# A change to a kernel

A Trainium2 kernel in raw Bass. Each change is traced through the code before it is run; then its result is given, and at the end why.

## The inputs

From the reference program:

~~~python
D_MODEL = 1024
BATCH = 1
SEQ = 256
DEPTH = 2
N_A_LAYERS = max(1, DEPTH // 2)
N_B_LAYERS = DEPTH - N_A_LAYERS
A_HEADS = D_MODEL // 128
A_HEAD_DIM = 64
A_V_DIM = 2 * A_HEAD_DIM
A_QK_WIDTH = A_HEADS * 2 * A_HEAD_DIM
A_V_WIDTH = A_HEADS * A_V_DIM
LAMBDA_INIT_BASE = 0.8
LAMBDA_INIT_AMP = 0.6
LAMBDA_INIT_RATE = 0.3
ROPE_THETA = 500000.0
ROT_DIM = A_HEAD_DIM // 4
B_HEADS = D_MODEL // 64
B_HEAD_DIM = 64
B_WIDTH = B_HEADS * B_HEAD_DIM
D_FF = -(-8 * D_MODEL // (3 * 256)) * 256
Q_BLOCK = 128
EPS = 1e-6
DEPTH_2 = 1
GRID_W = 64
CTX_LEN = 256
N_HEADS_M = 4
D_MLSTM = 1024
HEAD_DIM_M = D_MLSTM // N_HEADS_M
MLSTM_CHUNK = 128
CONV_W = 3
N_GROUPS_S = 4
D_SGU = 1024
GROUP_DIM_S = D_SGU // N_GROUPS_S
SGU_CHUNK = 128
D_FF_2 = 2816
N_MOD = 9
POS_BASE = 10000.0
F_BIAS_LO = 3.0
F_BIAS_HI = 6.0
PROJ_SIZES = (D_MLSTM, D_MLSTM, D_MLSTM, 4 * N_HEADS_M, D_MLSTM, D_SGU, D_SGU, D_MODEL, D_MODEL)
N_STATE_PIECES = 4
D_PROJ = sum(PROJ_SIZES)
def setup_inputs(seed=0):
    out = dict(first_inputs(seed))
    for name, value in second_inputs(seed + 1).items():
        if name != "x":
            out[name + "_2"] = value
    return out
def setup_inputs(seed=0):
    import zlib
    import numpy as np
    out = dict(_drawn_inputs(seed))
    spreads = {}
    factors = {'a_lambda_q2': 28.426,
     'a_subln_g': 2.877,
     'kv_norm_g': 15.724,
     'ffn_post_g': 3.616,
     'ctx_2': 8.0,
     'c_ctx_2': 5.57,
     'b_ada_2': 8.0,
     'g_ffn1_2': 8.0,
     'g_mix_2': 8.0,
     'b_gates_2': 2.862,
     'conv_qk_w_2': 64.0,
     'conv_qk_b_2': 64.0,
     'g_head_2': 64.0,
     'g_sgu_2': 8.0,
     'b_s_2': 8.0,
     'g_ffn2_2': 8.0}
    for name, (base, spread) in spreads.items():
        noise = np.random.default_rng([zlib.crc32(name.encode()), seed]).standard_normal(out[name].shape)
        drawn = base * np.exp(spread * noise) if base else spread * noise
        out[name] = __import__('jax').numpy.asarray(drawn.astype(out[name].dtype))
    for name, factor in factors.items():
        out[name] = (out[name] * factor).astype(out[name].dtype)
    return out
~~~

## The kernel

This version passes the check below. Parts that the changes do not touch are left out, as marked.

~~~python
import numpy as np
import concourse.bass as bass
from concourse import mybir
from contextlib import ExitStack
F32 = mybir.dt.float32
F32R = mybir.dt.float32r
ALU = mybir.AluOpType
ACT = mybir.ActivationFunctionType
AX = mybir.AxisListType.X
P = 128
D = 1024
T = 256
DFF = 2816
NF = DFF // P
NRAW = 5
# ... lines 16 to 24 left out
VEC = {}
# ... lines 26 to 28 left out
    VEC[_n] = (_r, _k)
# ... lines 30 to 34 left out
NV = 232
# ... lines 36 to 69 left out
def positions():
    t = np.arange(T)
    r, col = (t // 64).astype(np.float32), (t % 64).astype(np.float32)
# ... lines 73 to 79 left out
    def up(self, *what):
        self.n += self.by
        self.value[what] = self.n
        return self.sem, self.by
    def at(self, *what):
        return self.sem, self.value[what] if self.known else 1
# ... lines 86 to 88 left out
    def then_inc(self, sem, n):
        return self
NOTHING = Nothing()
class Engine:
    def __init__(self, e=None):
        self.e, self.seen = e, {}
    def wait_ge(self, sem, v):
        if self.seen.get(id(sem), 0) < v:
            self.seen[id(sem)] = v
            if self.e is not None:
                self.e.wait_ge(sem, v)
    def dma(self, dst, src):
        return NOTHING if self.e is None else self.e.dma_start(dst, src)
    def mm(self, o, l, r, start, stop, skip=False):
        return NOTHING if self.e is None else self.e.matmul(o, l, r, start=start, stop=stop, skip_group_check=skip)
    def tr(self, o, i, ident):
        return NOTHING if self.e is None else self.e.transpose(o, i, ident)
    def act(self, o, i, fn, bias=0.0, scale=1.0, acc=None):
        if self.e is None:
            return NOTHING
        if acc is None:
            return self.e.activation(o, i, fn, bias=bias, scale=scale)
        return self.e.activation(o, i, fn, bias=bias, scale=scale, accum_out=acc)
    def tt(self, o, a, b, f):
        return NOTHING if self.e is None else self.e.tensor_tensor(o, a, b, f)
# ... lines 114 to 121 left out
    def dot(self, o, junk, a, b):
        return NOTHING if self.e is None else self.e.tensor_tensor_reduce(junk, a, b, 1.0, 0.0, ALU.mult, ALU.add, o)
# ... lines 124 to 143 left out
def program(nc, I, out):
    ctx = ExitStack()
    with ctx:
        base = (nc.sbuf_base + 63) // 64 * 64
        limit = nc.sbuf_usable_end
        def at(name, shape, off, dt=F32):
            n = 1
            for s in shape[1:]:
                n *= s
            assert off + 4 * n <= limit, (name, off + 4 * n - limit)
            return nc.alloc_sbuf_tensor_at(name, list(shape), dt, offset=off)
# ... lines 155 to 166 left out
        fixed = Region(base)
        RAW = [fixed(f"raw{i}", [P, 2048]) for i in range(NRAW)]
        WH = [fixed(f"wh{i}", [P, 1024], F32R) for i in range(NHL)]
        WL = [at(f"wl{i}", [P, 2048], base + 8192 * i, F32R) for i in range(NRAW)]
        X = fixed("X", [P, 2, D])
        CG = fixed("CG", [P, NV])
        MODS = fixed("MODS", [P, 72, 2])
# ... lines 174 to 178 left out
        fixed.o += 2 * 8 * T * 4 + 256
        AB = fixed("AB", [P, 40])
# ... lines 181 to 192 stand in the diff
        HTH = f_("HTH", [P, NF, T], F32R)
        HTL = f_("HTL", [P, NF, T], F32R)
# ... lines 195 to 200 left out
        VA = a_("VA", [P, 2, D])
# ... lines 202 to 205 left out
        c_ = Region(r1)
# ... lines 207 to 213 left out
        r2 = c_.o
        HCH = c_("HCH", [P, 8, T], F32R)
# ... lines 216 to 221 stand in the diff
        w_ = Region(at0, at0 + 2048)
# ... lines 223 to 227 left out
        LI = k_("LI", [P, 2, 8])
        LF = k_("LF", [P, 2, 8])
# ... lines 230 to 236 stand in the diff
        mkT = m_("mkT", [P, 8, T])
        mk = m_("mk", [P, 2, D])
        mv = m_("mv", [P, 2, 4, 257])
        Hm = m_("Hm", [P, 2, D])
        DE = [m_(f"DE{i}", [P, 4, P]) for i in range(2)]
# ... lines 242 to 244 left out
        NUM = [n_(f"NUM{i}", [P, 257]) for i in range(6)]
# ... lines 246 to 249 left out
        VV = at("VV", [P, 2, D], r2)
# ... lines 251 to 260 left out
        def signal(name, by=1):
# ... lines 262 to 280 stand in the diff
        def col(name, k=0):
            o, _ = VEC[name]
# ... lines 283 to 295 left out
        def hidden_ready(name, h0=0):
# ... lines 297 to 314 left out
        A_TICKS, B_TICKS, U_TICKS, H_TICKS = ticks(4, 3), ticks(8, 3), ticks(4, 2), ticks(4, 3)
# ... lines 316 to 319 left out
        ctx_groups = ((0, 8), (8, 16), (16, 22))
# ... lines 321 to 327 stand in the diff
        cosb = GB[:, 0:T].unsqueeze(1).to_broadcast([P, 2, T])
        sinb = GB[:, T:2 * T].unsqueeze(1).to_broadcast([P, 2, T])
        def const(v):
            return lambda k: v
        def tensor_program(pe):
            free = [(i, ()) for i in range(8)]
            pieces, subs, ready_pieces, ready_subs = [0], [0], [0], [0]
            used, booked = set(), {}
            steps = []
            def take(*key):
                b, frees = free.pop(0)
                for sig, what in frees:
# ... lines 340 to 354 left out
            def look_ahead(depth=2):
                k = ready_pieces[0]
                held = sum(PIECES[j][3] for j in range(pieces[0], min(k, len(PIECES))))
                g = ready_subs[0] + 1 - NHL
                while k < len(PIECES) and not PIECES[k][3]:
                    k += 1
                j = k - NRAW
                loading = j < pieces[0]
                if held < depth and (g < 0 or g in used) and loading:
                    present()
            def rest_half(g):
                j, a, b, _ = SUBS[g]
                return WL[j % NRAW][:, a:b]
            def piece(src, nk, nn, split=True):
                j = pieces[0]
                pieces[0] += 1
                n = nk * nn
                cuts = [] if not split else [(0, n // 2), (n // 2, n)] if n > 1024 else [(0, n)]
                gs = list(range(subs[0], subs[0] + len(cuts)))
                subs[0] += len(cuts)
                if j == len(PIECES):
                    PIECES.append((src, nk, nn, split, gs))
                    SUBS.extend([j, a, b, 0] for a, b in cuts)
                while split and ready_pieces[0] <= j and ready_pieces[0] < len(PIECES):
                    present()
                    own_first[0] = False
                return j, gs
# ... lines 382 to 411 left out
            def moving(key, wt, row, n, kts, o, XH, XL, nk, ready):
                _, gs = piece(wsrc(wt, row + kts[0], len(kts), n, 512), len(kts), 512)
                last = kts[-1] == nk - 1
# ... lines 415 to 418 left out
            def sums(key, gs, order, kts, o, XH, XL, nk, ready):
                per = len(kts) // len(gs)
                last = kts[-1] == nk - 1
# ... lines 422 to 473 left out
            def gate_row(name, half, v, who):
                o = take(name, half)
                pe.wait_ge(*v_out.at("mods", 2 * v + half))
                for z in range(4):
                    c = 8 * v + 4 * half + z
                    m = pe.tr(o[:, z * P:z * P + P], MODS[:, c, who:who + 1].to_broadcast([P, P]), con("id"))
                m.then_inc(*p_small.up(name, half))
                give((name, half), a_out, name, "g", half)
# ... lines 482 to 497 left out
            def gates(name, XH, XL, ready, tm):
# ... lines 499 to 576 left out
            def attention_b(p, phase):
# ... lines 578 to 586 left out
                for hd in (2 * p, 2 * p + 1):
                    S, P_ = SA[2 * hd % 8], SA[2 * hd % 8 + 1]
                    if phase == 1:
                        o = ps("bs", hd)
                        pe.wait_ge(*v_att.at("bm", hd))
# ... lines 592 to 597 left out
                if phase == 2:
# ... lines 599 to 602 left out
                    for hd, a, S, v in pair:
                        pe.wait_ge(*v_att.at("bw", hd))
# ... lines 605 to 614 left out
            def norm_steps(*want):
                look_ahead(3)
                own_first[0] = True
                yield None
                own_first[0] = False
                yield want
            def block1_ffn(layer):
                n = f"f{layer}"
# ... lines 623 to 631 stand in the diff
                    o = [take(n, "tr", kp) for kp in range(4)]
# ... lines 633 to 714 left out
            def spatial():
# ... lines 716 to 722 left out
                pe.wait_ge(*d_bs.at("bs"))
                pe.tr(o[:, 0:4], BSR[:, :], C[0:4, 0:4]).then_inc(*p_small.up("bs"))
                give(("bs4",), v_small, "bs")
                yield
                for t in range(2):
                    for g2 in range(2):
                        o = take("sg", t, g2)
                        pe.wait_ge(*a_small.at("ws"))
# ... lines 731 to 740 left out
            def main():
                yield None
                look_ahead()
                pe.wait_ge(*d_id.at())
                to_halves("h0", blocks_of(OA), lambda t, k: v_norm.at("n0", t))
                yield None
                values = rows("av", wqkv, 2048, head("h0"), tail("h0"), 8, half_ready("h0"), lambda t, n0: (a_out, "av", t, n0))
                tick = iter(A_TICKS)
                for q, step in enumerate(A_STEPS):
# ... lines 750 to 756 left out
                                attention_a(p, phase)
# ... lines 758 to 771 stand in the diff
                for i in range(4):
                    stationary(("bk", i), I["kv_w"], 256 * i, head("hk"), tail("hk"), half_ready("hk"))
                    give(("bk", i), a_out, "bk", i)
                    yield 0
                for q, _ in enumerate(rows("bv", I["kv_w"], 1024, head("hk"), tail("hk"), 8, half_ready("hk"),
                                           lambda t, n0: (a_out, "bv", t, n0))):
# ... lines 778 to 784 stand in the diff
                    if step == "t":
# ... lines 786 to 788 left out
                    else:
                        stationary(("bq", step), I["b_w_q"][0], 256 * step, head("hq"), tail("hq"), half_ready("hq"))
                        give(("bq", step), a_out, "bq", step)
# ... lines 792 to 798 stand in the diff
                to_halves("hm", blocks_of(Hm), normed_ready("nm"), shifted=True)
                yield "gap", 1
# ... lines 801 to 814 left out
                side = rows("vv", win, 5136, head("hm"), tail("hm"), 8, half_ready("hm"), lambda t, n0: (a_out, "vv", t, n0))
# ... lines 816 to 837 left out
                sp = spatial()
# ... lines 839 to 846 left out
                gb = rows("lb", I["w_branch_b_2"][0], 0, head("hb"), tail("hb"), 8, half_ready("hb"),
# ... lines 848 to 868 left out
            def columns(n):
                o = take("col", n)
                pe.wait_ge(*d_cst.at())
                pe.wait_ge(*a_small.at("ada", n))
                for z in range(4):
# ... lines 874 to 880 stand in the diff
                    if half == 1 and n == 16:
                        booked["l", "g", 0] = piece(wsrc(I["w_ffn2_in_2"][0], 0, 8, 0, 256), 8, 256)
# ... lines 883 to 886 left out
                    raw = RAW[j % NRAW][:, :].rearrange("p (k n) -> p k n", k=4)
                    pe.wait_ge(*landed[j % NRAW].at(j))
                    pe.wait_ge(*a_small.at("cT"))
# ... lines 890 to 892 left out
                    m.then_inc(*ada_mm.up(j))
                    look_ahead()
# ... lines 895 to 910 stand in the diff
                yield 0
                for h0, h1 in ctx_groups:
# ... lines 913 to 922 stand in the diff
                    yield from rows(n + "d", I["w_ffn1_out_2"][0], 0, HCH, HCL, h1 - h0, hidden_ready(n, h0),
                                    lambda t, n0: (v_out, n + "d", t, n0), h0)
                yield 0
                to_halves("c2", blocks_of(YC), normed_ready("c2"), shifted=True)
                yield 0
                yield from gates("cg", head("c2"), tail("c2"), half_ready("c2"), FT[0])
                crows = lambda i: FT[i % 2][:, :]
                yield from conv_feats("cc", 1024, head("c2"), tail("c2"), half_ready("c2"), crows)
                to_rows("cc", 3, crows(3))
                yield 0
                yield from rows("cv", win, 2048, head("c2"), tail("c2"), 8, half_ready("c2"), lambda t, n0: (a_out, "cv", t, n0))
                for s in range(2):
                    for tick in U_TICKS:
                        for u, phase in tick:
                            if phase == 1:
                                d = u // 2
# ... lines 939 to 948 stand in the diff
                if own_first[0]:
                    LATE.add(len(steps))
            def ada_columns():
                if ada_open[0]:
                    next(streams["k"])
                    own_ops_first()
# ... lines 955 to 974 stand in the diff
                own_ops_first()
                steps.append("c")
            def filled(n):
# ... lines 978 to 984 stand in the diff
                if own_first[0]:
                    LATE.add(len(steps))
# ... lines 987 to 992 stand in the diff
                        ada_columns()
                if want is None:
                    continue
# ... lines 996 to 1003 stand in the diff
                    for _ in range(want[1]):
                        if own_first[0]:
                            LATE.add(len(steps))
# ... lines 1007 to 1018 stand in the diff
                        HELD.add(len(steps) - 1)
                elif want == 0 or want[0] == "side":
                    zeros += 1
                    rest_steps[0] = max(0, rest_steps[0] - 1)
                    last = until[want[1]] if want != 0 else 0
# ... lines 1024 to 1031 left out
                        if rest_steps[0] == 0:
                            ctx_step()
# ... lines 1034 to 1039 stand in the diff
            def split_due(step):
                while turn[0] < len(SUBS) and SUBS[turn[0]][3] <= step:
# ... lines 1042 to 1046 left out
                    act.wait_ge(*landed[j % NRAW].at(j))
                    act.act(WH[g % NHL][:, 0:b - a], RAW[j % NRAW][:, a:b], ACT.Copy).then_inc(*cast.up(g))
# ... lines 1049 to 1061 left out
            def to_shifted(name, scale, shift, temps):
                for kp in range(4):
                    tm, o = temps[kp % 2], ps(name, "tr", kp)
                    act.wait_ge(*turned.at(name, kp))
                    if kp >= 2:
                        act.wait_ge(*v_half.at(name, kp - 2))
# ... lines 1068 to 1079 left out
            def rows_out(name, dst):
                def evict(t, n0):
                    row_end(name, t, n0)
                    act.act(dst[:, t, n0:n0 + 512], ps(name, t, n0)[:, :], ACT.Copy).then_inc(*a_out.up(name, t, n0))
                return evict
            def value_rows(name, V):
                def evict(t, n0):
                    row_end(name, t, n0)
                    act.act(V[:, t, n0 // 256:n0 // 256 + 2, 0:256],
                            ps(name, t, n0)[:, :].rearrange("p (h d) -> p h d", h=2), ACT.Copy).then_inc(
                        *a_out.up(name, t, n0))
                return evict
            def square_rows(name):
                def evict(t, n0):
                    c = t + n0 // 256
                    row_end(name, t, n0)
                    if n0:
                        act.wait_ge(*a_norm.at(name, "sq", t, 0))
                    act.act(MT[t][:, :], ps(name, t, n0)[:, :], ACT.Square, acc=AB[:, 34 + c:35 + c]).then_inc(
                        *a_norm.up(name, "sq", t, n0))
# ... lines 1100 to 1113 left out
            def gate_row(name, half, G, factor):
                act.wait_ge(*p_small.at(name, half))
                act.act(G[:, 512 * half:512 * half + 512], ps(name, half)[:, :], ACT.Copy, 0.0, factor).then_inc(
                    *a_out.up(name, "g", half))
# ... lines 1118 to 1139 left out
            def gates(name):
# ... lines 1141 to 1182 left out
                        act.act(TA[h % 2][:, 0:384], ps("at", h)[:, 0:384], ACT.Copy).then_inc(*a_att.up("ta", h))
# ... lines 1184 to 1207 left out
                        act.act(S[:, :], ps("bs", hd)[:, 0:384], ACT.Exp).then_inc(*a_att.up("ba", hd))
# ... lines 1209 to 1268 left out
                act.act(WST[:, :, :].rearrange("p g t -> p (g t)"), ps("ws")[:, :], ACT.Copy).then_inc(
                    *a_small.up("ws"))
# ... lines 1271 to 1306 left out
            def main():
# ... lines 1308 to 1319 left out
                values, tick = rows(8, rows_out("av", VA)), iter(A_TICKS)
# ... lines 1321 to 1386 left out
                side = rows(8, rows_out("vv", VV))
# ... lines 1388 to 1414 left out
                sp = spatial()
# ... lines 1416 to 1428 left out
                gb = rows(8, nothing)
# ... lines 1430 to 1446 left out
                act.wait_ge(*g_out.at("ld", "x", 0))
                act.act(YF[:, 0, :], X[:, 0, :], ACT.Square, acc=small(S_MAIN, 1)).then_inc(*a_norm.up("end", "sq", 0))
                yield
                act.wait_ge(*g_out.at("ld", "x", 1))
# ... lines 1451 to 1459 left out
                act.wait_ge(*a_norm.at("end", 1))
# ... lines 1461 to 1473 stand in the diff
                evict(16)
# ... lines 1475 to 1486 stand in the diff
                to_shifted("c1", mod_scale(1), mod_shift(0, 1), FT)
                yield
# ... lines 1489 to 1498 stand in the diff
                    yield from rows(h1 - h0, nothing)
                yield from normed("c2", XC, YC, small(S_CTX, 16), v_out.at("d16d", "x", 1), g_out.at("d16d", "x", 1))
# ... lines 1501 to 1508 left out
                for s in range(2):
                    for tick in U_TICKS:
# ... lines 1511 to 1518 left out
                                    scaled(f"cu{s}", d, scan_tile(s, d), h, cv, FT[h % 2])
# ... lines 1520 to 1526 stand in the diff
                    split_due(i)
# ... lines 1528 to 1532 left out
        def vector_program(dve):
            turn, held_rest = [0], REST_LAST[:1]
            def split_due(step):
                while turn[0] < len(SUBS) and SUBS[turn[0]][3] <= step and turn[0] not in held_rest:
# ... lines 1537 to 1540 left out
                    dve.tt(WL[j % NRAW][:, a:b], RAW[j % NRAW][:, a:b], WH[g % NHL][:, 0:b - a].bitcast(F32),
                           ALU.subtract).then_inc(*rest.up(g))
            def next_after(i):
                i.then_inc(*link.up())
                dve.wait_ge(*link.here())
# ... lines 1546 to 1607 left out
            def gated(name, G, gname, x, temps):
                def evict(t, n0):
                    row_end(name, t, n0)
                    dve.wait_ge(*a_out.at(gname, "g", n0 // 512))
                    if n0:
                        dve.wait_ge(*(v_out.at(name, "x0", t) if (name, t) == ("lo", 1) else g_out.at(name, "x", t)))
                    tm, xs = temps[t][:, :], x[:, t, n0:n0 + 512]
                    dve.tt(tm, ps(name, t, n0)[:, :], G[:, n0:n0 + 512], ALU.mult).then_inc(*v_out.up(name, t, n0))
                    if n0:
                        dve.wait_ge(*v_out.at(name, t, n0))
                        dve.tt(xs, xs, tm, ALU.add).then_inc(*v_out.up(name, "x", t))
# ... lines 1619 to 1642 left out
            def scaled_rows(name, gb, M):
                def evict(t, n0):
                    row_end(name, t, n0)
                    dve.wait_ge(*d_gb.at(gb))
                    dve.wait_ge(*a_norm.at(name, "sq", t, n0))
                    dve.tt(M[:, t, n0:n0 + 512], ps(name, t, n0)[:, :], GB[:, n0:n0 + 512], ALU.mult).then_inc(
                        *v_norm.up(name, "mg", t, n0))
                    if name == "f1d" and n0 == 0:
                        dve.wait_ge(*d_pos.at("pos"))
                        dve.tt(X[:, t, :], X[:, t, :], POS[:, t, :], ALU.add).then_inc(*v_norm.up("pos", t))
                        dve.wait_ge(*v_norm.at("pos", t))
# ... lines 1654 to 1795 left out
                        dve.stt(P_[:, :], ps("bs", hd)[:, 0:384], 0.0, S[:, :], ALU.max, ALU.add).then_inc(
                            *v_att.up("bp", hd))
# ... lines 1798 to 1807 left out
                    dve.ts(SA[2 * hd % 8][:, :].bitcast(I32), ps("bs", hd)[:, 0:384].bitcast(I32), 0x7FFFFFFF,
                           ALU.bitwise_and).then_inc(*v_att.up("b0", hd))
# ... lines 1810 to 1826 left out
            def scan_head(s, h, phase):
                for d in range(2):
                    t = scan_tile(s, d)
                    gb, n4 = GS[:, 5 if d else 10, :], 2 * (h % 3) + d
                    N = NUM[n4]
                    if phase == 0:
                        E = DE[d][:, h, :]
# ... lines 1834 to 1947 left out
            def main():
# ... lines 1949 to 2033 left out
                side = rows(8, nothing)
# ... lines 2035 to 2061 left out
                sp = spatial()
# ... lines 2063 to 2069 left out
                gb = rows(8, branch_b)
# ... lines 2071 to 2082 left out
                evict = gated("lo", GB, "g5", X, MT)
# ... lines 2084 to 2096 left out
                evict = gated("ld", GB, "gl", X, MT)
# ... lines 2098 to 2103 left out
                dve.wait_ge(*d_gf.at("gf"))
# ... lines 2105 to 2116 left out
                dve.wait_ge(*g_out.at("ld", "x", 1))
                dve.stt(YF[:, 1, 0:512], X[:, 1, 0:512], small(S_MAIN + 10, 1), XC[:, 0, 0:512], ALU.mult, ALU.mult
                        ).then_inc(*v_norm.up("end", 1, 0))
            def total_of(n):
                parts = ps("col", n)[:, :].rearrange("p (z g w) -> p z w g", z=4, g=4)[:, :, 0:2, :]
                total = small(S_MOD, 8).rearrange("p (z w) -> p z w", z=4)
                b0 = VEC["b_ada_2"][0] + 4 * n
                if n > 0:
                    dve.wait_ge(*v_out.at("mods", n - 1))
                dve.wait_ge(*ada_mm.at("col", n))
                next_after(dve.red(total, parts, ALU.add))
                dve.wait_ge(*d_vec.at("vec"))
# ... lines 2129 to 2135 stand in the diff
                yield
                yield
                yield
# ... lines 2139 to 2147 stand in the diff
                yield
# ... lines 2149 to 2151 left out
                for h0, h1 in ctx_groups:
                    n = f"d{h0}"
                    if h0 == 16:
                        dve.wait_ge(*d_wg.at("wg"))
# ... lines 2156 to 2165 left out
                dve.wait_ge(*g_out.at("d16d", "x", 1))
# ... lines 2167 to 2175 left out
                for s in range(2):
                    for tick in U_TICKS:
                        for u, phase in tick:
                            if phase == 1:
                                d = u // 2
# ... lines 2181 to 2187 stand in the diff
                    split_due(i)
# ... lines 2189 to 2193 left out
        def gpsimd_program(pool):
# ... lines 2195 to 2203 left out
            def hidden(name, temps, H, L, pairs, h0):
                for c in pairs:
# ... lines 2206 to 2208 left out
                    pool.tt(L[:, k:k + 2, :], two(temps[c % 2][:, :]), H[:, k:k + 2, :].bitcast(F32), ALU.subtract
                            ).then_inc(*g_out.up(name, "hl", c))
                    yield
            def gated(name, x, temps):
                def evict(t, n0):
                    if n0 == 0:
                        xs = x[:, t, 0:512]
                        pool.wait_ge(*v_out.at(name, t, 0))
                        pool.tt(xs, xs, temps[t][:, :], ALU.add).then_inc(*g_out.up(name, "x", t))
                return evict
            def conv_scale():
                for i in range(4):
                    dst = mqT[:, 2 * i:2 * i + 2, :].rearrange("p k t -> p (k t)")
                    pool.wait_ge(*a_out.at("cq", i))
                    pool.ts(dst, dst, 0.0625, ALU.mult).then_inc(*g_out.up("cq", i))
# ... lines 2224 to 2259 left out
            def main():
# ... lines 2261 to 2318 left out
                sp = spatial()
# ... lines 2320 to 2327 left out
                gb = rows(8, nothing)
# ... lines 2329 to 2335 left out
                evict = gated("lo", X, MT)
# ... lines 2337 to 2341 left out
                pool.dma(XC[:, 0, :], I["g_final_2"].partition_broadcast(P)).then_inc(*d_gf.up("gf"))
# ... lines 2343 to 2345 left out
                evict = gated("ld", X, MT)
# ... lines 2347 to 2356 left out
            def ada():
# ... lines 2358 to 2366 stand in the diff
            def context():
                yield
                yield
                for h0, h1 in ctx_groups:
                    n = f"d{h0}"
                    yield from hidden(n, FT, HCH, HCL, range(h0 // 2, h1 // 2), h0)
                    if h0 == 0:
                        for _ in range(2):
                            yield
                    yield from rows(h1 - h0, gated(n + "d", XC, FT))
                yield
                yield
                pool.wait_ge(*v_out.at("d16d", "x", 1))
                pool.mset(cv[:, :, :, 256:257], 1.0)
                pool.mset(MST[:, :], 0.0).then_inc(*g_small.up("mst"))
                for _ in range(6):
                    yield
                for _ in range(4):
                    yield
                yield
                for _ in rows(8, nothing):
                    yield
                for s in range(2):
                    for tick in U_TICKS:
                        yield
# ... lines 2392 to 2398 stand in the diff
            sp.dma(X[:, :, :], I["x"][0].rearrange("(t p) d -> p t d", p=P)).then_inc(*d_x.up("x"))
            for j, (src, nk, nn, split, _) in enumerate(PIECES):
                if j >= NRAW:
# ... lines 2402 to 2407 stand in the diff
                    *landed[j % NRAW].up(j))
                if j == 1:
                    sp.dma(LV[:, :], I["vec"][:, NV:NV + 256]).then_inc(*d_lam.up("lam"))
                    sp.dma(C[:, P:CK], I["cst"][:, P:CK]).then_inc(*d_cst.up())
            for t, q in ((0, 0), (0, 1), (1, 0)):
                z = slice(512 * q, 512 * q + 512)
                sp.wait_ge(*v_norm.at("end", t, q))
                sp.dma(out[0, t * P:t * P + P, z], YF[:, t, z]).then_inc(*d_out.up(t, q))
            sp.wait_ge(d_out.sem, 64)
        for _ in range(2):
# ... lines 2418 to 2441 left out
            gpsimd_program(Engine(eng))
# ... lines 2443 to 2449 stand in the diff
def kernel(**inputs):
# ... lines 2451 to 2455 left out
    arrays, args = {}, {}
    for name in _INS:
        arrays[name] = _np.ascontiguousarray(inputs[name])
# ... lines 2459 to 2464 stand in the diff
        args[name] = nc.dram_tensor(f"in_{name}_dram", a.shape, _mybir.dt.from_np(a.dtype), kind="ExternalInput").ap()
# ... lines 2466 to 2469 left out
~~~

## The check

Each version is built for the chip and then run in the instruction-level simulator with its race detector on. The run must end, and the outputs must be finite and agree with the reference within bounds. A version can fail by a data race, a semaphore race, a deadlock, NaN or inf, wrong values, a read of memory that it has not written, or a refusal by the build. The simulator fills memory that was never written with NaN and refuses most reads of bytes that still belong to an earlier tile.

## Change 1, to the kernel above

~~~diff
--- before.py
+++ after.py
@@ -181,12 +181,12 @@
         C = fixed("C", [P, CK])
         SM = fixed("SM", [P, 208])
         MT = [fixed(f"MT{i}", [P, 512]) for i in range(2)]
+        CBX = at("CBX", [P, D], fixed.o)
         FT = [fixed(f"FT{i}", [P, 512]) for i in range(2)]
-        at0 = fixed.o
-        AT = fixed("AT", [P, 512])
         GB = fixed("GB", [P, D])
         cT = fixed("cT", [P, 8, 32])
         SG = [fixed(f"SG{i}", [P, 512]) for i in range(2)]
+        JUNK = nc.alloc_sbuf_tensor_at("JUNK", [P, D], mybir.dt.bfloat16, offset=fixed.o - 2048)
         r0 = fixed.o
         r1 = r0 + 45 * 1024 + 544
         f_ = Region(r0 + 288, r1)
@@ -216,6 +216,10 @@
         HCL = c_("HCL", [P, 8, T], F32R)
         YC = at("YC", [P, 2, D], r2)
         GC = c_("GC", [P, D])
+        top = c_.o
+        at0 = c_.o
+        AT = c_("AT", [P, 512])
+        CB = at("CB", [P, D], at0)
         k_ = Region(r2)
         ckv = k_("ckv", [P, 2, D])
         cv = k_("cv", [P, 2, 4, 257])
@@ -230,7 +234,7 @@
         GS = k_("GS", [P, 12, 16])
         rT = k_("rT", [8, T])
         MST = k_("MST", [P, 24])
-        assert k_.o <= c_.o
+        assert k_.o <= top
         CS = at("CS", [P, 2, 8, 257], r1)
         m_ = Region(r0, r1)
         mqT = m_("mqT", [P, 8, T])
@@ -262,19 +266,20 @@
             every.append(Signal(ctx.enter_context(nc.semaphore(f"s_{name}")), by))
             return every[-1]
         landed = [signal(f"landed{i}", 16) for i in range(NRAW)]
-        d_x, d_id, d_cst, d_vec, d_lam, d_gb, d_ctx, d_bg, d_wg, d_pos, d_ws, d_bs, d_gf, d_out = (
-            signal(n, 16) for n in ("x", "id", "cst", "vec", "lam", "gb", "ctx", "bg", "wg", "pos", "ws", "bs",
-                                    "gf", "out"))
+        d_x, d_id, d_cst, d_vec, d_lam, d_gb, d_cb, d_cbx, d_ctx, d_bg, d_wg, d_pos, d_ws, d_bs, d_gf, d_out = (
+            signal(n, 16) for n in ("x", "id", "cst", "vec", "lam", "gb", "cb", "cbx", "ctx", "bg", "wg", "pos", "ws",
+                                    "bs", "gf", "out"))
         consumed, tile0, ada_mm, turned, scored, scanned, p_small = (
             signal(n) for n in ("consumed", "tile0", "ada_mm", "turned", "scored", "scanned", "p_small"))
         cast, a_turned, a_out, a_norm, a_att, a_scan, a_small = (
             signal(n) for n in ("cast", "a_turned", "a_out", "a_norm", "a_att", "a_scan", "a_small"))
-        rest, v_half, v_out, v_norm, v_att, v_scan, v_small, link = (
-            signal(n) for n in ("rest", "v_half", "v_out", "v_norm", "v_att", "v_scan", "v_small", "link"))
+        rest, dotted, dotted_x, v_half, v_out, v_norm, v_att, v_scan, v_small, link = (
+            signal(n) for n in ("rest", "dotted", "dotted_x", "v_half", "v_out", "v_norm", "v_att", "v_scan", "v_small", "link"))
         g_out, g_norm, g_att, g_small = (
             signal(n) for n in ("g_out", "g_norm", "g_att", "g_small"))
         PIECES, SUBS, BANK, GROUP, ORDER, LATE, HELD = [], [], {}, {}, [], set(), set()
         CONV_FIRST, REST_LAST = set(), []
+        WIDE = {}
         def con(name):
             o, w = CC[name]
             return C[:, o:o + w]
@@ -321,7 +326,7 @@
         wqkv, win = I["a_w_qkv"][0], I["w_in_2"][0]
         GATE_PE = (9, 15)
         BOTH = (("d0", "g", 0), ("e", "g", 0), ("cq", 0), ("l", "g", 0))
-        ADA_AT = ((7, 14, 20), (8, 15))
+        WIDE_ROUNDS, BOTH_TO = range(4, 16), 10
         SIDE = [0, 1, 0, 0, 0, 0, 0, 1, 1, 0, 0, 0, 0, 0]
         I32 = mybir.dt.int32
         SWAP = list(range(8, 16)) + list(range(8)) + list(range(16, 32))
@@ -623,9 +628,11 @@
                 to_halves(n, blocks_of(YF), normed_ready("n" + n))
                 yield "gap", 1
                 for q, _ in enumerate(hidden(n, I["ffn_w_gate_up"][layer], head(n), tail(n), half_ready(n), range(11))):
-                    yield "ada" if q in ADA_AT[layer] else 0 if layer else ("side", "gates")
+                    wide_due[0] = int(q in (2, 4) or q > 4 and q % 4 < 3) if layer == 0 else 1
+                    yield 0 if layer else ("side", "gates")
                 for q, _ in enumerate(rows(n + "d", I["ffn_w_down"][layer], 0, HTH, HTL, NF, hidden_ready(n))):
-                    yield "ctx" if layer and q == 3 else "ada" if q == 5 else 0
+                    wide_due[0] = int(q < 11) if layer == 0 else int(q < 2)
+                    yield "ctx" if layer and q == 3 else 0
                 yield from norm_steps("gap", 2)
             def block2_ffn(n, w_in, w_out, first):
                 if not first:
@@ -758,14 +765,14 @@
                     else:
                         stationary(("aqk", step), wqkv, 256 * step, head("h0"), tail("h0"), half_ready("h0"))
                         give(("aqk", step), a_out, "aqk", step)
-                    yield ("ada+fill" if q == 15 else "held fill" if q == 16 else "ctx") if q in (14, 15, 16) else None if step == "t" else ("side", "d0")
+                    yield ("fill" if q == 15 else "held fill" if q == 16 else "ctx") if q in (14, 15, 16) else None if step == "t" else ("side", "d0")
                 own_first[0] = False
-                yield "gap+ada", 1
+                yield "gap", 1
                 to_halves("ha", blocks_of(OA), lambda t, k: (a_norm if t else v_norm).at("oa", t, k))
                 yield "gap", 1
                 for q, _ in enumerate(rows("aw", I["a_w_o"][0], 0, head("ha"), tail("ha"), 8, half_ready("ha"))):
                     yield 0
-                yield from norm_steps("gap+ada", 2)
+                yield from norm_steps("gap", 2)
                 yield from block1_ffn(0)
                 to_halves("hk", blocks_of(OA), normed_ready("n1"))
                 yield "gap", 1
@@ -778,7 +785,7 @@
                     yield None
                     own_first[0] = held[0] = q == 2
                 own_first[0] = True
-                yield "ada"
+                yield "fill"
                 own_first[0] = False
                 tick = iter(B_TICKS)
                 for step, then in zip(B_STEPS, B_STEPS[1:] + (0,)):
@@ -792,7 +799,7 @@
                         yield 0
                 yield "gap", 1
                 yield from rows("bw", I["b_w_o"][0], 0, head("ho"), tail("ho"), 8, half_ready("ho"))
-                yield from norm_steps("gap+ada", 2)
+                yield from norm_steps("gap", 2)
                 yield from block1_ffn(1)
                 yield from block2_ffn("e", I["w_ffn1_in_2"][0], I["w_ffn1_out_2"][0], True)
                 yield from norm_steps("gap", 2)
@@ -874,7 +881,7 @@
                     m = pe.tr(o[:, z * P:z * P + P], AT[:, z * P:z * P + P], con("id"))
                 m.then_inc(*ada_mm.up("col", n))
                 give(("col", n), v_out, "mods", n)
-            ada_count, ada_open, own_first, held = [0], [False], [False], [False]
+            ada_count, ada_open, own_first, held, wide_due = [0], [False], [False], [False], [0]
             def products(n):
                 o = take("ada", n)
                 for half in range(2):
@@ -895,16 +902,26 @@
                 GROUP["ada", n] = j
                 give(("ada", n), a_small, "ada", n)
             def ada():
-                for n in range(18):
+                for n in (0, 1, 2, 3, 16, 17):
                     yield from products(n)
                     yield 0
                     if n > 15:
                         columns(n)
                         yield 0
             def ada_turns():
-                for n in range(16):
+                for n in range(4):
                     columns(n)
                     yield 0
+            def wide():
+                yield 0
+                yield 0
+                for n in WIDE_ROUNDS:
+                    for half in range(2):
+                        at = 512 * (n - 4) + 256 * half
+                        WIDE[n, half], _ = piece(I["w_adaT"][at:at + 256, :].rearrange("(z p) k -> p z k", p=P), 2, D,
+                                                 False)
+                        yield 0
+                        yield 0
             def ctx_main():
                 yield 0
                 to_halves("c1", blocks_of(YC), normed_ready("c1"), shifted=True)
@@ -913,10 +930,9 @@
                     n = f"d{h0}"
                     for q, _ in enumerate(hidden(n, I["w_ffn1_in_2"][0], head("c1"), tail("c1"), half_ready("c1"),
                                                  range(h0 // 2, h1 // 2))):
-                        if h0 == 0 and q == 7:
-                            gate_row("gc", 0, 2, 1)
                         yield 0
                     if h0 == 0:
+                        gate_row("gc", 0, 2, 1)
                         yield 0
                         gate_row("gc", 1, 2, 1)
                         yield 0
@@ -939,10 +955,11 @@
                                 for h in (2 * (u % 2), 2 * (u % 2) + 1):
                                     update(f"cu{s}", d, scan_tile(s, d), h, ckv, FT[h % 2])
                         yield 0
-            streams = {"m": main(), "c": ctx_main(), "a": ada(), "k": ada_turns()}
+            streams = {"m": main(), "c": ctx_main(), "a": ada(), "k": ada_turns(), "w": wide()}
             light = {0: 1, 1: 1, 10: 1, 11: 1, 38: 2, 39: 1, **{q: 1 for q in range(40, 46)}, 50: 1,
                      **{q: 1 for q in range(55, 65)}}
-            needs = {1: 4, 8: 5, 10: 6, 28: 10}
+            needs = {1: 4, 10: 5, 11: 6, 12: 10}
+            wide_at = [0]
             until = {"d0": 2, "gates": 12, "conv": 51, "end": 65}
             ctx_at, rest_steps, due = [0], [0], [0]
             def own_ops_first():
@@ -955,20 +972,29 @@
                     steps.append("k")
                     ada_open[0] = False
                     ada_count[0] += 1
+            def wide_steps(n):
+                for _ in range(n):
+                    next(streams["w"])
+                    wide_at[0] += 1
+                    steps.append("w")
+            def rounds_done():
+                return ada_count[0] if ada_count[0] < 4 else 4 + max(0, wide_at[0] - 2) // 4
             def ada_step():
                 ada_columns()
-                if ada_count[0] < 16:
+                if ada_count[0] < 4:
                     next(streams["a"])
                     own_ops_first()
                     steps.append("a")
                     ada_open[0], due[0] = True, int(zeros < 12)
             def ctx_step():
                 at = ctx_at[0]
-                if ada_count[0] + ada_open[0] < needs.get(at, 0):
+                if ada_count[0] + ada_open[0] < min(4, needs.get(at, 0)):
                     ada_step()
                     return
-                if ada_count[0] < needs.get(at, 0):
+                if ada_count[0] < min(4, needs.get(at, 0)):
                     ada_columns()
+                if rounds_done() < needs.get(at, 0):
+                    return
                 ctx_at[0] += 1
                 rest_steps[0] = light.get(at, 0)
                 next(streams["c"])
@@ -978,7 +1004,7 @@
                 goal = pieces[0] + n
                 while pieces[0] < goal and ctx_at[0] < 55 and ctx_at[0] not in light:
                     ctx_step()
-                if pieces[0] < goal:
+                if pieces[0] < goal and ada_count[0] < 4:
                     ada_step()
             zeros = 0
             for want in streams["m"]:
@@ -987,6 +1013,8 @@
                     if held[0]:
                         HELD.add(len(steps))
                 steps.append("m")
+                wide_steps(wide_due[0])
+                wide_due[0] = 0
                 if want == 0 or want is not None and want[0] == "side":
                     due[0] -= 1
                     if due[0] < 0:
@@ -996,8 +1024,6 @@
                 if want == "drain":
                     while ctx_at[0] < 65:
                         ctx_step()
-                elif want == "ada":
-                    ada_step()
                 elif want == "ctx":
                     ctx_step()
                 elif want != 0 and want[0] == "last":
@@ -1007,12 +1033,6 @@
                             HELD.add(len(steps))
                         next(streams["a"])
                         steps.append("a")
-                elif want != 0 and want[0] == "gap+ada":
-                    filled(want[1])
-                    ada_step()
-                elif want == "ada+fill":
-                    ada_step()
-                    filled(1)
                 elif want in ("fill", "held fill"):
                     filled(1)
                     if want != "fill":
@@ -1034,6 +1054,7 @@
                 else:
                     filled(want[1])
             steps.append("m")
+            assert wide_at[0] == 2 + 4 * len(WIDE_ROUNDS), wide_at
             ORDER[:] = steps
         def scalar_program(act):
             turn = [0]
@@ -1461,13 +1482,13 @@
                 act.dma(out[0, P:2 * P, 512:1024], YF[:, 1, 512:1024]).then_inc(*d_out.up(1, 1))
                 yield
             def ada():
-                def evict(n):
+                def evict(n, last=None):
                     act.wait_ge(*ada_mm.at(GROUP.get(("ada", n), 0)))
-                    if n > 0:
-                        act.wait_ge(*ada_mm.at("col", n - 1))
+                    if last is not None:
+                        act.wait_ge(*ada_mm.at("col", last))
                     act.act(AT[:, :], ps("ada", n)[:, :], ACT.Copy).then_inc(*a_small.up("ada", n))
-                for n in range(16):
-                    evict(n)
+                for n in range(4):
+                    evict(n, n - 1 if n else None)
                     yield
                 act.wait_ge(*p_small.at("mg", "z"))
                 act.wait_ge(*v_small.at("mg", "t"))
@@ -1475,12 +1496,22 @@
                 yield
                 yield
                 yield
-                evict(17)
+                evict(17, 16)
                 yield
                 yield
             def ada_turns():
-                for n in range(16):
-                    yield
+                for n in range(4):
+                    yield
+            def wide():
+                yield
+                act.wait_ge(*d_cb.at("cb"))
+                act.act(CB[:, :], CB[:, :], ACT.Silu).then_inc(*a_small.up("cb"))
+                act.wait_ge(*d_cbx.at("cbx"))
+                act.act(CBX[:, :], CBX[:, :], ACT.Silu).then_inc(*a_small.up("cbx"))
+                yield
+                for _ in WIDE_ROUNDS:
+                    for _ in range(4):
+                        yield
             def context():
                 yield from normed("c1", XC, YC, small(S_CTX, 16), d_ctx.at("ctx"))
                 act.wait_ge(*v_norm.at("abc1"))
@@ -1489,10 +1520,9 @@
                 for h0, h1 in ctx_groups:
                     n = f"d{h0}"
                     for q, _ in enumerate(hidden(n, SG[1], FT, HCH, range(h0 // 2, h1 // 2), h0)):
-                        if h0 == 0 and q == 7:
-                            gate_row("gc", 0, GC, 0.5)
                         yield
                     if h0 == 0:
+                        gate_row("gc", 0, GC, 0.5)
                         yield
                         gate_row("gc", 1, GC, 0.5)
                         yield
@@ -1520,7 +1550,7 @@
                         yield
             act.dma(CG[:, :], I["vec"][:, 0:NV]).then_inc(*d_vec.up("vec"))
             act.dma(C[:, 0:P], I["cst"][:, 0:P]).then_inc(*d_id.up())
-            streams = {"m": main(), "c": context(), "a": ada(), "k": ada_turns()}
+            streams = {"m": main(), "c": context(), "a": ada(), "k": ada_turns(), "w": wide()}
             ended = []
             for i, s in enumerate(ORDER):
                 if i not in LATE:
@@ -2129,7 +2159,7 @@
                 dve.tt(MODS[:, 4 * n:4 * n + 4, :], total, CG[:, b0:b0 + 4].unsqueeze(2).to_broadcast([P, 4, 2]),
                        ALU.add).then_inc(*v_out.up("mods", n))
             def ada():
-                for n in range(16):
+                for n in range(4):
                     yield
                 yield
                 total_of(16)
@@ -2139,9 +2169,36 @@
                 total_of(17)
                 yield
             def ada_turns():
-                for n in range(16):
+                for n in range(4):
                     total_of(n)
                     yield
+            def wide():
+                yield
+                yield
+                dve.wait_ge(*a_small.at("cb"))
+                dve.wait_ge(*a_small.at("cbx"))
+                for n in WIDE_ROUNDS:
+                    who = 2 if n < BOTH_TO else 1
+                    for half in range(2):
+                        j = WIDE.get((n, half), 0)
+                        for z in range(2):
+                            q, raw = 4 * n + 2 * half + z, RAW[j % NRAW][:, D * z:D * z + D]
+                            if z == 0:
+                                dve.wait_ge(*landed[j % NRAW].at(j))
+                            if who == 2:
+                                if q > 4 * WIDE_ROUNDS[0]:
+                                    dve.wait_ge(*dotted_x.at(q - 1))
+                                dve.dot(MODS[:, q, 1:2], JUNK[:, :], raw, CBX[:, :]).then_inc(*dotted_x.up(q))
+                            m = dve.dot(MODS[:, q, 0:1], raw, raw, CB[:, :])
+                            if z == 1:
+                                m.then_inc(*dotted.up(j))
+                            if z == 1 and half == 1:
+                                b0 = VEC["b_ada_2"][0] + 4 * n
+                                dve.wait_ge(*dotted.at(j))
+                                dve.tt(MODS[:, 4 * n:4 * n + 4, 0:who], MODS[:, 4 * n:4 * n + 4, 0:who],
+                                       CG[:, b0:b0 + 4].unsqueeze(2).to_broadcast([P, 4, who]), ALU.add).then_inc(
+                                    *v_out.up("mods", n))
+                            yield
             def context():
                 dve.wait_ge(*d_ctx.at("ctx"))
                 normed("c1", XC, YC, S_CTX)
@@ -2181,7 +2238,7 @@
                                 for h in (2 * (u % 2), 2 * (u % 2) + 1):
                                     update(f"cu{s}", d, scan_tile(s, d), h, s == 0)
                         yield
-            streams = {"m": main(), "c": context(), "a": ada(), "k": ada_turns()}
+            streams = {"m": main(), "c": context(), "a": ada(), "k": ada_turns(), "w": wide()}
             ended = []
             for i, s in enumerate(ORDER):
                 if i not in LATE and i not in CONV_FIRST:
@@ -2358,9 +2415,19 @@
                 for n in range(22):
                     yield
             def ada_turns():
-                for n in range(15):
-                    yield
-                pool.wait_ge(*ada_mm.at("col", 15))
+                for n in range(3):
+                    yield
+                pool.wait_ge(*ada_mm.at("col", 3))
+                pool.dma(CB[:, :], I["c_2"][0].partition_broadcast(P)).then_inc(*d_cb.up("cb"))
+                yield
+            def wide():
+                pool.wait_ge(*g_out.at("d0", "hl", 2))
+                pool.wait_ge(*g_out.at("d0", "hl", 3))
+                pool.dma(CBX[:, :], I["c_ctx_2"].partition_broadcast(P)).then_inc(*d_cbx.up("cbx"))
+                yield
+                for _ in range(4 * len(WIDE_ROUNDS)):
+                    yield
+                pool.wait_ge(*v_out.at("mods", 15))
                 pool.dma(BG[:, :], I["b_gates_2"][0].partition_broadcast(P)).then_inc(*d_bg.up("bg"))
                 pool.dma(WG[:, :, :], win[:, 3072:3088].rearrange("(k p) n -> p k n", p=P)).then_inc(*d_wg.up("wg"))
                 yield
@@ -2392,7 +2459,7 @@
             pool.mset(cT[:, :, :], 0.0).then_inc(*g_small.up("cT"))
             pool.wait_ge(*d_x.at("x"))
             pool.dma(GB[:, 0:2 * T], I["cst"][:, CK:CW]).then_inc(*d_gb.up("rot"))
-            streams = {"m": main(), "c": context(), "a": ada(), "k": ada_turns()}
+            streams = {"m": main(), "c": context(), "a": ada(), "k": ada_turns(), "w": wide()}
             ended = [s for s in ORDER if next(streams[s], "end") == "end"]
             assert ended == ["m"], ended
         def sync_program(sp):
@@ -2402,6 +2469,8 @@
                     _, _, _, was_split, gs = PIECES[j - NRAW]
                     if was_split:
                         sp.wait_ge(*consumed.at(gs[-1]))
+                    elif j - NRAW in WIDE.values():
+                        sp.wait_ge(*dotted.at(j - NRAW))
                     else:
                         sp.wait_ge(*ada_mm.at(j - NRAW))
                 sp.dma(RAW[j % NRAW][:, 0:nk * nn].rearrange("p (k n) -> p k n", k=nk), src).then_inc(
@@ -2443,7 +2512,7 @@
 _INS = [
     "x", "a_w_qkv", "a_w_o",
     "kv_w", "b_w_q", "b_w_o", "mix_post_g", "ffn_post_g", "ffn_w_gate_up", "ffn_w_down",
-    "ctx_2", "w_ada_2", "w_ffn1_in_2", "w_ffn1_out_2", "w_in_2",
+    "c_2", "c_ctx_2", "ctx_2", "w_ada_2", "w_ffn1_in_2", "w_ffn1_out_2", "w_in_2",
     "b_gates_2", "g_sgu_2", "w_s_2", "b_s_2", "w_branch_a_2",
     "w_branch_b_2", "w_out_2", "w_ffn2_in_2", "w_ffn2_out_2", "g_final_2",
 ]
@@ -2459,6 +2528,7 @@
     arrays["cst"] = constants()
     arrays["pos"] = positions()
     arrays["vec"] = vectors(inputs)
+    arrays["w_adaT"] = _np.ascontiguousarray(_np.asarray(inputs["w_ada_2"])[0, :, 2048:8192].T)
     ins = {}
     for name, a in arrays.items():
         ins[f"in_{name}_dram"] = a
~~~

### Trace

1. The hunks, in order.
- CBX (4096 bytes) is laid over FT0 and FT1. AT leaves `fixed`. JUNK (bf16, 2048 bytes) is laid over SG[1].
- AT moves to the end of `c_` after GC, and CB (4096 bytes) starts at the same `at0`. The `k_` assert uses `top`.
- New semaphores are d_cb, d_cbx, dotted and dotted_x, and there is a dictionary WIDE.
- Tensor schedule: rounds 4 to 15 leave `ada` for `wide`, the "ada" yields go, `gate_row("gc",0)` moves one step later, and `needs` changes.
- ScalarE: Silu on CB and CBX. VectorE: dots into MODS.
- Pool: loads of CB and CBX, with BG/WG moved to the end of `wide`.
- SP: waits on `dotted` for wide pieces. Host: `w_adaT`, `c_2`, `c_ctx_2`.

2. Does every engine give the same number of `wide` steps? Tensor: 2 + 12·2·2 = 50. ScalarE: 1 + 1 + 48 = 50. VectorE: 2 + 12·2·2 = 50. Pool: 1 + 48 + 1 = 50. The assert wants 2 + 4·12 = 50.
Demand: layer 0 hidden gives q=2, q=4, and 13 of q=5..21 (7, 11, 15 and 19 skipped), so 15 if hidden yields 22 times. Rows give `q < 11`, so 11. That makes 26. Layer 1 gives 22 + 2, for a total of 50. `ada_turns` has 4 yields on each engine. Counts agree.

3. Are indices and values right? Piece (n, half) takes `w_adaT` rows 512(n-4)+256half, which are columns 512n+256half of w_ada after the 2048 offset. With z the chunk is 4n+2half+z = q. First: n=4, q=16, columns 2048..2175. Middle: n=9, half 1, z=1, q=39. Last: n=15, q=63, columns 8064..8191, end 8192. The bias index `b0 = ... + 4 * n` matches `total_of`. Column 0 uses CB from c_2, column 1 CBX from c_ctx_2, and `gate_row(..., 2, 1)` reads column 1. Rounds 4..9 cover v=2..4 for both. For rounds 10 to 15 column 1 is no longer written; no printed reader takes it, and the left-out mod readers cannot be settled.

4. Can the Pool wait on `g_out.at("d0","hl",3)` at wide step 0 come before Pool issues that write? Context calls: 0, 1, hidden 2..9. One side step and the "ctx" yield bring ctx_at to 2. Then "fill", "held fill" give 4, two "gap",1 give 6, norm "gap",2 gives 8, the f0 "gap",1 gives 9, and the step at f0 q=0 gives 10, at one piece per hidden step. Calls 0..9 are therefore queued before f0 q=2, with hl 2 and 3 among them. `needs[1]=4` is checked inside `ctx_step`, so the four old rounds come first. No cycle.

5. CBX over FT: who else touches FT while it lives? Pool's hl subtractions read FT for c=2 and c=3, and both are waited before the DMA. ACT waits d_cbx, and the dots wait a_small. The next printed FT users are d0d rows at ctx 12, and `needs 12: 10` holds them until rounds_done is 10: wide_at = 26 gives 4+24//4 = 10, reached at the end of f0 rows. VectorE, which reads CBX, is also the engine that writes FT in d0d, later on its own queue and behind the `dotted.at(j)` wait of round 9's bias add. Closed.

6. JUNK over SG[1]: context hidden passes `SG[1]` on ScalarE. d0's hidden is complete through hl 3 before CBX loads, and VectorE waits a_small cbx before the first dot. Successive JUNK writes wait `dotted_x.at(q - 1)` for q=17..39; q=16 has no predecessor. d8's SG[1] write comes after d0d in the step order, and its inputs descend from banks and rows that VectorE evicts after the dots. Main's SG use is left out.

7. RAW: the CBX dot reads raw, then the CB dot writes raw in place, a write after a read on one queue. Piece j lands under `landed[j % NRAW].at(j)`; SP refills only after `dotted.at(j - NRAW)`, fired by the z=1 CB dot, the last use. The z=0 dots are earlier on that FIFO queue. The bias add waits `dotted.at(j)` of half 1, so the column results are complete. The Trainium skill warns that a DVE read after write needs a semaphore; this wait supplies it. WIDE is filled by the tensor program, whose ORDER the others need, so the second pass has the real j.

8. CB over AT: Pool waits `ada_mm.at("col", 3)`, the last transpose reading AT before rounds 16 and 17. Silu waits d_cb. WG/BG, if they lie at at0, load after `v_out.at("mods", 15)`, which follows every dot. `evict(16)` drops its col 15 wait, but it follows waits on `mg` results that come after the gates needing WG. Closed.

9. Space: AT leaving `fixed` lowers r1 by 2048, AT in `c_` restores the old end, and CB extends 2048 past it. `at()` asserts the limit; the total cannot be formed from the printed lines. Growth is 2 KiB.

10. Can d16's `dve.wait_ge(*d_wg.at("wg"))` sit ahead of the dots that release Pool's WG load? Calls: d0d 12..15, d8 16..23, d8d 24..27, d16 from 28. After f0 ctx_at is 12; gaps 2+1, the new "fill", the six "fill" yields of the B steps, then 1+2+1 bring it to 26 by f1. The old schedule released WG only after f1 rows q=5 and carried the same gaps plus "ctx" at q=3. The new one releases at q=1, before that "ctx", with one extra fill earlier. Its position is no further than the old one at release. It closes by that comparison, with the left-out lines as residue.

11. Can `ctx_step` spin when it returns on `rounds_done()`? `filled` loops only when ctx_at is not in `light`; 10 and 11 are in `light`, and 12 meets 10 rounds before the post-f0 gap. "drain" comes after all 16. gc rows at calls 10 and 11 ask for rounds 5 and 6, the mods 4 and 5 they wait for. Closed.

12. Operands: the dots read fp32 SBUF from partition 0, with an fp32 [P,1] result. JUNK's bf16 is a discarded product; the accumulator result is fp32 in MODS. Silu is an ACT function in the Trainium skill's list. Four more semaphores are a small growth.

13. Weighing: the riskiest new access is the CBX load over FT, closed by the hl 2 and 3 waits and by `needs 12: 10`. Residues are the space limit, the left-out ctx spreading, and hidden readers of MODS column 1. No fault follows from the printed lines, so a pass is forecast.

Verdict before the run: it passes the check (chance of passing: 70 in 100).

### Result

The version deadlocked.

~~~text
DeadlockException: Deadlock detected!
simulate(): machine quiescent with 59 timeline(s) still parked — deadlock:
  core 0 I-12925: parked on SemWait { wait: SyncWait { sync_type: semaphore, id: 100, ant_name: Some("s_landed0"), wait_mode: sem_ge_imm, wait_value: Some(176), wait_reg: None }, receive_overhead_ns: 8 }
  core 0 I-15252: parked on SemWait { wait: SyncWait { sync_type: semaphore, id: 128, ant_name: Some("s_cast"), wait_mode: sem_ge_imm, wait_value: Some(77), wait_reg: None }, receive_overhead_ns: 7 }
[cut]
~~~

## Why change 1 failed

Another version passed the same check. Against the failing version:

~~~diff
--- before.py
+++ after.py
@@ -337,7 +337,7 @@
         def tensor_program(pe):
             free = [(i, ()) for i in range(8)]
             pieces, subs, ready_pieces, ready_subs = [0], [0], [0], [0]
-            used, booked = set(), {}
+            used, booked, undotted = set(), {}, set()
             steps = []
             def take(*key):
                 b, frees = free.pop(0)
@@ -364,7 +364,7 @@
                 while k < len(PIECES) and not PIECES[k][3]:
                     k += 1
                 j = k - NRAW
-                loading = j < pieces[0]
+                loading = j < pieces[0] and j not in undotted
                 if held < depth and (g < 0 or g in used) and loading:
                     present()
             def rest_half(g):
@@ -920,6 +920,7 @@
                         at = 512 * (n - 4) + 256 * half
                         WIDE[n, half], _ = piece(I["w_adaT"][at:at + 256, :].rearrange("(z p) k -> p z k", p=P), 2, D,
                                                  False)
+                        undotted.add(WIDE[n, half])
                         yield 0
                         yield 0
             def ctx_main():
@@ -977,6 +978,8 @@
                     next(streams["w"])
                     wide_at[0] += 1
                     steps.append("w")
+                    if wide_at[0] % 2 == 0:
+                        undotted.clear()
             def rounds_done():
                 return ada_count[0] if ada_count[0] < 4 else 4 + max(0, wide_at[0] - 2) // 4
             def ada_step():
~~~

The wide rounds put a RAW slot's release on VectorE, and that release can be queued behind work that needs the slot refilled.

`wide()` books a piece in one step. VectorE does the z=0 dots in that step and the z=1 dots, which raise `dotted.up(j)`, only in the next wide step. In between, `look_ahead` accepts `loading = j < pieces[0]`: booked counts as released. It can then present the split of piece j + NRAW, and `split_due` queues its cast and rest ahead of the z=1 dots.

The cycle: VectorE's rest waits for the cast; ScalarE's cast waits on `landed`; SP's load waits on `dotted.at(j - NRAW)`; that increment stands behind the rest on VectorE.

The message shows a timeline waiting for `s_landed0` to reach 176, and 176/16 = 11 loads of slot 0, so piece 50, whose predecessor is piece 45 (likely a wide piece). A second timeline is parked on `s_cast` at 77, likely the rest.

The repair adds booked wide pieces to `undotted`, makes `look_ahead` refuse them, and clears the set after every second wide step, when the z=1 step is queued. That cures the ordering. The rule is the code's waits plus strict FIFO on VectorE and ScalarE, which the Trainium skill states; such a cycle would hang a chip too (not run).

The trace in hindsight. Step 7 went wrong. It quoted "SP refills only after `dotted.at(j - NRAW)`, fired by the z=1 CB dot" as protection and stopped there. It assumed that VectorE always reaches that dot, without asking what `split_due` could place before it.

Running the step 2 schedule would have shown the gap. The seventh wide step, at q=10, books a piece; q=11 has none; the eighth, at q=12, does its z=1 dots. The `m` steps between them may present a split, since `look_ahead` tests only `j < pieces[0]`.

In the passing kernel the same test stands, but there slots are released by `consumed` and `ada_mm`; the printed `ada_mm` increments come from TensorE matmuls, so the release does not sit behind VectorE's rest.

Steps 4, 10 and 11 looked for cycles only through Pool, `d_wg` and `ctx_step`; none visited `look_ahead`. Step 2's counts, 26 and 24, hold. Step 13's "No fault follows from the printed lines" was wrong as well: the test in `look_ahead`, SP's wait on `dotted` and the order of the dots are all printed.

To carry over. When a change moves the release of a ring slot to another engine's in-order queue, check that no look-ahead can queue, ahead of that release on the same engine, work that waits for the slot's next load.
